# A change to a kernel

A Trainium2 kernel in Tile. Each change is traced through the code before it is run; then its result is given, and at the end why.

## The inputs

From the reference program:

~~~python
D_MODEL = 1024
BATCH = 1
SEQ = 128
DEPTH = 1
DEC_BATCH = 1
DEC_SEQ = 256
PAST_LEN = 128
GRID_W = 64
MIX_WIDTH = D_MODEL
MLSTM_WIDTH = MIX_WIDTH // 2
MLSTM_HEADS = 4
MLSTM_HEAD_DIM = MLSTM_WIDTH // MLSTM_HEADS
FOURIER_WIDTH = MIX_WIDTH - MLSTM_WIDTH
FOURIER_GROUPS = 4
FOURIER_GROUP_DIM = FOURIER_WIDTH // FOURIER_GROUPS
N_GATES = 4 * MLSTM_HEADS
Q_OFF = 0
K_OFF = MLSTM_WIDTH
V_OFF = 2 * MLSTM_WIDTH
O_OFF = 3 * MLSTM_WIDTH
G_OFF = 4 * MLSTM_WIDTH
F_OFF = G_OFF + N_GATES
IN_COLS = F_OFF + FOURIER_WIDTH
CHUNK = 128
N_EXPERTS = 32
TOP_K = 4
D_FF = D_MODEL
SWIGLU_LIMIT = 7.0
SWIGLU_ALPHA = 1.702
MOE_BLOCK = 128
DEEPNORM_ALPHA = (2 * DEPTH) ** 0.25
DEEPNORM_BETA = (8 * DEPTH) ** -0.25
LN_EPS = 1e-5
kernel_name = "hymba_mlstm_fnet_moe_deepnorm_diffusion_step"
F32 = jnp.float32
_drawn_inputs = setup_inputs
def setup_inputs(seed: int = 0) -> dict:
    key = jax.random.key(seed)
    ks = jax.random.split(key, 24)
    nrm = lambda k, s: jax.random.normal(k, s, F32)
    H, DH = MLSTM_HEADS, MLSTM_HEAD_DIM
    gate_bias = jnp.concatenate([
        0.1 * nrm(ks[0], (DEPTH, H)),
        3.0 + 0.5 * nrm(ks[1], (DEPTH, H)),
        0.1 * nrm(ks[2], (DEPTH, H)),
        3.0 + 0.5 * nrm(ks[3], (DEPTH, H)),
    ], axis=-1)
    return {
        "x_prompt": nrm(ks[4], (BATCH, SEQ, D_MODEL)),
        "x_sample": nrm(ks[5], (DEC_BATCH, DEC_SEQ, D_MODEL)),
        "state_C": 0.1 * nrm(ks[6], (DEC_BATCH, DEPTH, 2, H, DH, DH)),
        "state_n": 0.1 * nrm(ks[7], (DEC_BATCH, DEPTH, 2, H, DH)),
        "state_m": jax.random.uniform(ks[8], (DEC_BATCH, DEPTH, 2, H), F32, 0.0, 3.0),
        "c": nrm(ks[9], (DEC_BATCH, D_MODEL)),
        "c_ctx": nrm(ks[10], (D_MODEL,)),
        "w_ada": 0.5 * D_MODEL ** -0.5 * nrm(ks[11], (DEPTH, D_MODEL, 6 * D_MODEL)),
        "b_ada": 0.02 * nrm(ks[12], (DEPTH, 6 * D_MODEL)),
        "w_in": D_MODEL ** -0.5 * nrm(ks[13], (DEPTH, D_MODEL, IN_COLS)),
        "gate_bias": gate_bias,
        "mlstm_norm_w": 1.0 + 0.02 * nrm(ks[14], (DEPTH, MLSTM_WIDTH)),
        "w_out": DEEPNORM_BETA * MIX_WIDTH ** -0.5 * nrm(ks[15], (DEPTH, MIX_WIDTH, D_MODEL)),
        "ln1_w": 1.0 + 0.02 * nrm(ks[16], (DEPTH, D_MODEL)),
        "ln1_b": 0.02 * nrm(ks[17], (DEPTH, D_MODEL)),
        "router_w": D_MODEL ** -0.5 * nrm(ks[18], (DEPTH, D_MODEL, N_EXPERTS)),
        "router_b": 0.01 * nrm(ks[19], (DEPTH, N_EXPERTS)),
        "w_gate_up": D_MODEL ** -0.5 * nrm(ks[20], (DEPTH, N_EXPERTS, D_MODEL, 2 * D_FF)),
        "b_gate_up": 0.02 * nrm(ks[21], (DEPTH, N_EXPERTS, 2 * D_FF)),
        "w_down": DEEPNORM_BETA * D_FF ** -0.5 * nrm(ks[22], (DEPTH, N_EXPERTS, D_FF, D_MODEL)),
        "b_down": 0.02 * nrm(ks[23], (DEPTH, N_EXPERTS, D_MODEL)),
        "ln2_w": 1.0 + 0.02 * nrm(jax.random.fold_in(key, 101), (DEPTH, D_MODEL)),
        "ln2_b": 0.02 * nrm(jax.random.fold_in(key, 102), (DEPTH, D_MODEL)),
    }
def setup_inputs(seed=0):
    import zlib
    import numpy as np
    out = dict(_drawn_inputs(seed))
    spreads = {}
    factors = {'state_C': 7.381,
     'state_n': 8.0,
     'state_m': 8.0,
     'mlstm_norm_w': 128.49,
     'router_b': 25.33,
     'b_gate_up': 26.873,
     'b_down': 8.0,
     'ln2_w': 20.188,
     'ln2_b': 20.681}
    for name, (base, spread) in spreads.items():
        noise = np.random.default_rng([zlib.crc32(name.encode()), seed]).standard_normal(out[name].shape)
        drawn = base * np.exp(spread * noise) if base else spread * noise
        out[name] = jnp.asarray(drawn.astype(out[name].dtype))
    for name, factor in factors.items():
        out[name] = (out[name] * factor).astype(out[name].dtype)
    return out
~~~

## The kernel

This version passes the check below. Parts that the changes do not touch are left out, as marked.

~~~python
import math
from itertools import zip_longest
from contextlib import ExitStack
import numpy as np
import concourse.bass as bass
import concourse.tile as tile
from concourse import mybir
from concourse.bass import ds
from concourse._compat import with_exitstack
FT = mybir.dt.float32
FR = mybir.dt.float32r
I32 = mybir.dt.int32
# ... lines 13 to 17 left out
D = 1024
T = 384
NB = 3
H = 4
NE = 32
# ... lines 23 to 31 left out
def make_plan():
    sizes = [[64, 64]] + [KINDS[k] for k in SEQUENCE]
    units, at = [], 0
    for z in sizes:
        units.append(list(range(at, at + len(z))))
# ... lines 37 to 43 left out
UNITS, SIZES, SIZE, RANKS = make_plan()
ORDER = list(range(NE))
# ... lines 46 to 49 left out
def tables():
# ... lines 51 to 58 left out
    c[:, C_CAP:C_CAP + NE] = SIZE
# ... lines 60 to 77 left out
def tile_layer(ctx, tc, x_prompt, x_sample, state_C, state_n, state_m, c, c_ctx, w_ada, b_ada, w_in,
               gate_bias, mlstm_norm_w, w_out, ln1_w, ln1_b, router_w, router_b, w_gu, b_gu, w_dn,
               b_dn, ln2_w, ln2_b, t_cst, t_dft, t_pos, y_prompt, y_sample, new_C, new_n, new_m,
               dbg=None):
    nc = tc.nc
    PE, DVE, ACT, POOL, SP = nc.tensor, nc.vector, nc.scalar, nc.gpsimd, nc.sync
    ctx.enter_context(tc.manual_schedule())
    ringp = ctx.enter_context(tc.tile_pool(name="ring", bufs=RING))
    keep = ctx.enter_context(tc.tile_pool(name="keep", bufs=1))
# ... lines 87 to 89 left out
    def ring(a, b):
        w = ringp.tile([128, 4096], FT, name="w")
# ... lines 92 to 103 left out
    def dump(name, ap):
        if dbg and name in dbg:
            POOL.dma_start(dbg[name], ap)
    cst = keep.tile([128, C_N], FT, name="cst")
    def iota(n, e):
        io = cst[:, C_IO:C_IO + n].rearrange("p (b e s) -> p b e s", b=1, e=1)
        return io.to_broadcast([128, NB, e, n])
# ... lines 111 to 114 left out
    tX = [keep.tile([128, D], FT, name=f"tX{b}") for b in range(NB)]
# ... lines 116 to 119 left out
    og = p1.tile([128, NB, 512], FT, name="og")
    C0 = p1a.tile([128, 8, 129], FT, name="C0")
    v1 = p1a.tile([128, NB, H, 129], FT, name="v1")
# ... lines 123 to 135 left out
    SP.dma_start(cst[:, 0:128], t_cst[:, 0:128])
    for b in (1, 2):
        SP.dma_start(tX[b], x_sample[0, (b - 1) * 128:b * 128])
    SP.dma_start(crow[0:8], c.rearrange("o (k p) -> (o k) p", p=128))
    SP.dma_start(crow[8:16], c_ctx.rearrange("(k p) -> k p", p=128))
    win, ada = {}, {}
    def load_ada(g, i):
        w = ring(2, 2048)
        SP.dma_start(w, w_ada[0, i * 256:(i + 1) * 256, g * 2048:(g + 1) * 2048].rearrange("(k p) n -> p k n", p=128))
# ... lines 145 to 148 left out
    def load_win(name, off):
        w = ring(8, 512)
        SP.dma_start(w, w_in[0, :, off:off + 512].rearrange("(k p) n -> p k n", p=128))
# ... lines 152 to 154 left out
    for i, w in enumerate(ada0):
        for a in range(2):
            SP.dma_start(w[:, :, 256 * a:256 * a + 256],
                         w_ada[0, :, 1024 * a + 256 * i:1024 * a + 256 * i + 256].rearrange("(k p) n -> p k n", p=128))
        if i == 0:
            SP.dma_start(tX[0], x_prompt[0])
            SP.dma_start(wg, w_in[0, :, 2048:2064].rearrange("(k p) n -> p k n", p=128))
        for k in {0: (0,), 1: (1,), 3: (2, 3)}.get(i, ()):
            SP.dma_start(kw_[:, 2 * k:2 * k + 2], w_in[0, 256 * k:256 * k + 256, 512:1024].rearrange("(k p) n -> p k n", p=128))
    SP.dma_start(cst[:, 128:], t_cst[:, 128:])
    gb = p1.tile([128, 1], FT, name="gb")
    m0 = p1.tile([36, 1], FT, name="m0")
    POOL.memset(m0, 0.0)
    dft = p1.tile([128, 902], FT, name="dft")
    POOL.memset(csT, 0.0)
# ... lines 170 to 183 left out
    SP.dma_start(C0[:, :, 0:128], state_C[0, 0].rearrange("d h p n -> p (d h) n"))
# ... lines 185 to 191 left out
    SP.dma_start(dft, t_dft)
    wo = []
    for i in range(2):
        w = ring(8, 512)
        SP.dma_start(w, w_out[0, :, i * 512:(i + 1) * 512].rearrange("(k p) n -> p k n", p=128))
        wo.append([w])
    wo[0].append(ring(8, 512).bitcast(FR))
    early = ring(2, 2048)
    wo[0].append(ring(8, 512).bitcast(FR))
# ... lines 201 to 208 left out
    def ahead(i):
        while todo and len(cut) <= i:
            cut.append(todo.pop(0)())
    with tc.tile_pool(name="psA", bufs=1, space=PSUM, reuse_waits="tile") as psA:
# ... lines 213 to 274 left out
        for i, (hi, lo) in enumerate(wgs):
            src = wg[:, 4 * i:4 * i + 4].rearrange("p k (q n) -> p k q n", q=4)
            wide = lambda t: t.rearrange("p k (q n) -> p k q n", q=4)[:, :, :, 0:4]
            POOL.memset(hi.bitcast(FT), 0.0)
            POOL.memset(lo.bitcast(FT), 0.0)
            POOL.tensor_copy(wide(hi), src)
            POOL.tensor_sub(wide(lo), src, wide(hi).bitcast(FT))
        for q in range(4):
            POOL.dma_start(gb[32 * q:32 * q + 4], gate_bias[0, 4 * q:4 * q + 4].unsqueeze(1))
        for d in range(2):
            POOL.dma_start(m0[32 * d:32 * d + 4], state_m[0, 0, d].unsqueeze(1))
# ... lines 286 to 296 left out
        POOL.memset(rowt, 0.0)
# ... lines 298 to 324 left out
    POOL.memset(v1[:, :, :, 128:129], 1.0)
    dbn = dram.tile([2, 6 * D], FT, name="dbn")
    with tc.tile_pool(name="psB", bufs=1, space=PSUM, reuse_waits="tile") as psB:
# ... lines 328 to 348 left out
        def proj_N(n, evac, *between):
            p = [bankB(i) for i in range(3)]
            for c_ in range(4):
                w = cut[4 * n + c_]
                for b in range(NB):
# ... lines 354 to 387 left out
        def gates_3():
            ACT.activation(R[64:100], bb, AF.Exp, scale=-1.0)
            ACT.activation(fr, MM, AF.Exp, scale=-1.0, bias=m0)
            for d in range(2):
                POOL.dma_start(new_m[0, 0, d].unsqueeze(1), bb[32 * d:32 * d + 4, 127 * (1 - d):127 * (1 - d) + 1])
# ... lines 393 to 397 left out
        def columns():
# ... lines 399 to 402 left out
            for b in range(NB):
# ... lines 404 to 416 left out
        def ada_rest(g_, i):
# ... lines 418 to 425 left out
            for cnd in range(2):
                (ACT if g_ == 1 else SP).dma_start(dbn[cnd, g_ * 2048:(g_ + 1) * 2048].rearrange("(t n) -> t n", t=4), mr[cnd:128:32])
        Wt = {}
        we = p1a.tile([128, 2, H], FT, name="we")
        def weights(h):
# ... lines 431 to 440 left out
            for d in range(2):
# ... lines 442 to 446 left out
                POOL.affine_select(E[:, lo:lo + 384], E[:, lo:lo + 384], pattern=[[0, 3], [1 - 2 * d, 128]], compare_op=OP.is_ge,
# ... lines 448 to 459 left out
        def head_mm(h):
            pN = pair("n")
            pI = pair("i")
            for d in range(2):
                for b in range(NB):
# ... lines 465 to 471 left out
        def head_out(h):
# ... lines 473 to 494 left out
            for b in range(NB):
# ... lines 496 to 498 left out
        def head_norm(h):
            hh, mv = Nm.pop(h)
            rstd(mv[:, :, 1])
            for b in range(NB):
                DVE.tensor_scalar(og[:, b, h * 128:(h + 1) * 128], hh[:, b], mv[:, b, 0:1], mv[:, b, 1:2], op0=OP.subtract, op1=OP.mult)
        def heads_T():
            pT = [pair("n")[:, 0], pair("i")[:, 0], psB.tile([128, 512], FT, name="a"), bankB(1)]
            for b in range(NB):
# ... lines 507 to 534 left out
        def state_w(d):
# ... lines 536 to 538 left out
            POOL.tensor_mul(kws_[d], kn, we[:, d].unsqueeze(2).to_broadcast([128, H, 128]))
        def state(d):
# ... lines 541 to 545 left out
            SP.dma_start(new_C[0, 0, d].rearrange("h p n -> p h n"), Cn[:, :, 0:128])
# ... lines 547 to 559 left out
        def mod_loads():
            for cnd in range(2):
                SP.dma_start(sm[32 * cnd:32 * cnd + 32, 0:4], rd(dbn[cnd, 2 * D:6 * D]))
# ... lines 563 to 580 left out
        SP.dma_start(early, w_gu[0, ORDER[0], 0:256].rearrange("(k p) n -> p k n", p=128))
# ... lines 582 to 585 left out
        head_norm(0)
        head_out(2)
        for i in range(2):
            wo_split(i, 0)
        proj_N(3, ev_o, lambda: (mod_loads(), fourier_B(0), fourier_A(2), head_norm(1), head_out(3), wo_split(2, 0), wo_split(3, 0)),
               lambda: (mod_rest(), fourier_B(1), fourier_A(3), wo_split(2, 1), wo_split(3, 1)),
               lambda: (fourier_B(2), head_norm(2), head_norm(3), fourier_B(3), wo_split(0, 1)))
        ACT.dma_start(new_n[0, 0].rearrange("d h p -> h d p"), nn.rearrange("h (d p) -> h d p", d=2))
        bc = {}
        def load_bc(cnd, *names):
            for nm_, tag in names:
                t = bc[nm_, cnd] = p2.tile([128, D], FT, name=tag)
                SP.dma_start(t, bcast(dab[{"g1": 0, "A": 2, "D": 4}[nm_], cnd:cnd + 1]))
        mH = keep.tile([128, 8, T], FR, name="mH", tag="B")
        mL = bcp.tile([128, 8, T], FR, name="mL", tag="mT")
        for gr in range(4):
            split(fo[gr], mH[:, 4 + gr], mL[:, 4 + gr])
        heads_T()
        wo_split(1, 1)
        wo[1].append(ring(8, 512).bitcast(FR))
        for i in range(4, 8):
            wo_split(i, 0)
        ACT.preload_act_table_set("natural_log_exp_and_others")
        dump("og", og)
    ph1.close()
    ringh = ctx.enter_context(tc.tile_pool(name="ringh", bufs=2, reuse_waits="tile"))
    ringq = ctx.enter_context(tc.tile_pool(name="ringq", bufs=RING2 - 1, reuse_waits="tile"))
    late = ctx.enter_context(tc.tile_pool(name="late", bufs=1, reuse_waits="tile"))
    eidi = late.tile([1, NE], I32, name="eidi")
    code = late.tile([128, NB, NE], FT, name="code")
    gate = late.tile([128, NB, NE], FT, name="gate")
    PmQ = late.tile([128, NE, 4], FR, name="PmQ")
    cnts = late.tile([32, NE], FT, name="cnts")
    key = late.tile([32, NE], FT, name="key")
    sc32 = late.tile([32, NE], FT, name="sc32")
    cl = late.tile([32, 8], FT, name="cl")
    Ms = [(late.tile([128, 3], FT, name="m2", bufs=3), late.tile([128, 2, 6], FT, name="s6", bufs=3)) for _ in range(NB)]
    m2 = [late.tile([128, 3], FT, name="m3", bufs=3) for _ in range(NB)]
    aff = late.tile([128, 2, 8], FT, name="aff")
    WT = {("g", ORDER[0], 0): [early[:, k] for k in range(2)]}
    rings = [ringh, ringq, ringp, ringp, ringp, ringq, ringp]
    def slot(a, b, whole=False, hold=False):
        pool = ringp if hold else next(p for p in rings if p is not ringh or not whole)
        rings.remove(pool)
        if not hold:
            rings.append(pool)
        n = 2 if pool is ringh else 1
        return [pool.tile([128, 4096 // n], FT, name="w").rearrange("p (a b) -> p a b", a=a // n) for _ in range(n)]
    def fill(tiles, src, parts=1):
        parts = max(parts, len(tiles))
        a = src.shape[1]
        rows = [t[:, k] for t in tiles for k in range(a // len(tiles))]
        for q in range(parts):
            t, n, lo = tiles[q * len(tiles) // parts], a // parts, q * (a // parts)
            at = lo % (a // len(tiles))
            SP.dma_start(t[:, at:at + n], src[:, lo:lo + n])
        return rows
    def which(j):
        return ds(SP.value_load(eidi[0:1, j:j + 1], min_val=0, max_val=NE - 1), 1) if j > 1 else slice(j, j + 1)
    def load_gu(j):
        ex = which(j)
        for i in range(4):
            if ("g", j, i) in WT:
                continue
            WT["g", j, i] = fill(slot(2, 2048), w_gu[0, ex, i * 256:(i + 1) * 256].rearrange("o (k p) n -> p (o k) n", p=128))
            yield
    def load_dn(j):
        ex = which(j)
        if j == ORDER[-1]:
            for i, parts in enumerate((1, 2)):
                src = w_dn[0, ex, :, i * 512:(i + 1) * 512].rearrange("o (k p) n -> p (o k) n", p=128)
                WT["d", j, i] = fill(slot(8, 512), src, parts)
            return
        for i in (1, 0) if j == ORDER[0] else (0, 1):
            src = w_dn[0, ex, i * 512:(i + 1) * 512].rearrange("o (k p) n -> p (o k) n", p=128)
            if i and j == ORDER[0]:
                w, w1 = keep.tile([128, 3, D], FT, name="w0", tag="B"), mo.tile([128, D], FT, name="y1", bufs=1)
                SP.dma_start(w, src[:, 0:3])
                SP.dma_start(w1, src[:, 3])
                WT["d", j, i] = [w[:, k] for k in range(3)] + [w1]
# ... lines 666 to 672 stand in the diff
            if on_dve:
                DVE.tensor_scalar(x, pl[:, jj], aff[:, 1, j:j + 1], aff[:, 0, j:j + 1], op0=OP.mult, op1=OP.add)
            else:
                ACT.activation(x, pl[:, jj], AF.Identity, bias=aff[:, 0, j:j + 1], scale=aff[:, 1, j:j + 1])
        DVE.tensor_add(XT, XT, pc)
    p2 = ph2.enter_context(tc.tile_pool(name="p2", bufs=1, reuse_waits="tile"))
    gu0 = load_gu(ORDER[0])
    next(gu0)
    O0 = p2.tile([128, NB, 128], FT, name="O0")
    load_bc(1, ("g1", "g1c"))
    uq0 = [p2.tile([128, 4, 128], FT, name="uq")]
    sel = p2.tile([128, 4, NE], FT, name="sel")
    csb = p2.tile([128, 4, NE], FT, name="csb")
    rwA = p2.tile([128, 2, 8, NE], FT, name="rwA")
    Dc = p2.tile([128, D], FT, name="Dc")
    tiny = [p2.tile([128, 44], FT, name="tiny", bufs=2) for _ in range(2)]
    next(gu0)
    load_bc(0, ("g1", "g1"))
    prep = p2.tile([128, D], FT, name="prep")
    rwB, rw = (prep[:, q:q + 256].rearrange("p (k e) -> p k e", k=8) for q in (0, 256))
    rb, rs, mrow = prep[:, 512:544], prep[:, 768:896].rearrange("p (i e) -> p i e", i=4), prep[:32, 896:1024]
    SP.dma_start(rw, router_w[0].rearrange("(k p) n -> p k n", p=128))
    SP.dma_start(rb, bcast(router_b))
    SP.dma_start(mrow, dab[1:3].rearrange("i c (k p) -> (i c k) p", p=128))
    bc["D", 1] = Dc
    SP.dma_start(Dc, bcast(dab[4, 1:2]))
    list(gu0)
    dx = dram.tile([128, D], FT, name="dx")
    POOL.memset(sel, 0.0)
    Pm = PmQ[:, :, 0].bitcast(FT)
    POOL.memset(PmQ.bitcast(FT), 0.0)
    tri = cst[:, C_TRI:C_TRI + 128]
    ecol = cst[:32, C_E:C_E + 1]
    with tc.tile_pool(name="psC", bufs=2, space=PSUM, reuse_waits="tile") as psC:
        pp = psC.tile([128, 4, NE], FT, name="pp", bufs=1)
        plg = psC.tile([128, 3, NE], FT, name="lg", bufs=1)
        pm0 = [psC.tile([128, 512], FT, name="pm")]
        pu0 = [psC.tile([128, 4, 128], FT, name="pu")]
        xt = [psC.tile([128, 4, 128], FT, name="xt") for _ in range(2)]
        uq = {}
        halves = (slice(0, 512), slice(512, 1024))
        Pj = {}
        def out_rows(b, i, between={}, part=None):
            if part != 1:
                Pj[b, i] = pm0.pop() if pm0 else psC.tile([128, 512], FT, name="pm")
            pm = Pj[b, i]
            bs = slice(b * 128, (b + 1) * 128)
            for n, k in enumerate((4, 5, 6, 7, 0, 1, 2, 3)):
                if n in between:
                    between[n]()
                yield
                m, w = (mH[:, k, bs], mL[:, k, bs]), [t[:, k] for t in wo[i][1:]]
                for t, (x, y) in enumerate(terms(m, w)):
                    if part is None or part == (t != 1):
                        PE.matmul(pm, x, y, start=(n == 0 and t == (part == 0) and part != 1), stop=(n == 7 and t == 2 and part != 0))
        def out_mm(*args):
            weave(out_rows(*args))
        def out_half(b, i):
            p, x = Pj.pop((b, i)), tX[b][:, halves[i]]
            DVE.tensor_mul(p, p, bc["g1", 0 if b else 1][:, halves[i]])
            yield
            DVE.scalar_tensor_tensor(x, x, ALPHA, p, op0=OP.mult, op1=OP.add)
            yield
            DVE.bn_stats(Ms[b][1][:, i], x)
            if i:
                yield
                DVE.bn_aggr(Ms[b][0][:, 0:2], Ms[b][1])
        def weave(*gs):
            for _ in zip_longest(*gs):
                pass
        def out_norm(b):
            mean, rs_, nm = (Ms[b][0][:, q:q + 1] for q in range(3))
            rstd(rs_)
            ACT.activation(nm, mean, AF.Copy, scale=-1.0)
            ACT.activation(nm, nm, AF.Copy, scale=rs_)
            if b:
                ACT.activation(tX[b], tX[b], AF.Identity, bias=nm, scale=rs_)
                return
            nc_ = p2.tile([128, D], FT, name="g1c")
            ACT.activation(nc_, tX[b], AF.Identity, bias=nm, scale=rs_)
            ACT.dma_start(dx, nc_)
            context.append(nc_)
# ... lines 755 to 836 left out
        def gather_0(b, *js):
            for jj in range(*js):
                if b == 0 and jj % 4 == 0:
                    xc.append(psC.tile([128, 512], FT, name="pm").rearrange("p (c n) -> p c n", c=4))
# ... lines 841 to 844 left out
        wo[1].append(ringq.tile([128, 4096], FT, name="w").rearrange("p (a b) -> p a b", a=8).bitcast(FR))
# ... lines 846 to 853 left out
        gu1 = load_gu(ORDER[1])
# ... lines 855 to 881 left out
        cTr = late2.tile([96, 2 * NB * 128], FT, name="cT")
        cT = cTr[0:32].rearrange("p (i b n) -> p i b n", i=2, b=NB)
# ... lines 884 to 898 left out
        for q in range(4):
            POOL.dma_start(raw[32 * q:32 * q + 32].rearrange("e (g n) -> e g n", g=2),
                           b_gu[0].rearrange("e (g n) -> e g n", g=2)[:, :, 256 * q:256 * q + 256])
        split(raw, bgu[:, 0], bgu[:, 1])
        POOL.dma_start(rows1[0:2], ln1_w.rearrange("o (h n) -> (o h) n", h=2))
        POOL.dma_start(rows1[2:4], ln1_b.rearrange("o (h n) -> (o h) n", h=2))
        POOL.tensor_scalar(rows1, rows1, ALPHA, None, op0=OP.mult)
        POOL.dma_start(rows[0:4], dab[3].rearrange("c (h n) -> (c h) n", h=2))
        POOL.dma_start(rows[4:6], ln2_w.rearrange("o (h n) -> (o h) n", h=2))
        POOL.dma_start(rows[6:8], ln2_b.rearrange("o (h n) -> (o h) n", h=2))
# ... lines 909 to 914 left out
    tH = [mo.tile([128, D], FR, name=f"tH{b}", bufs=1) for b in range(NB)]
    tL = []
    def halve(b):
        low = mo.tile([128, D], FR, name="y0", bufs=1)
        ACT.activation(tH[b], tX[b], AF.Copy)
        DVE.tensor_sub(low, tX[b], tH[b].bitcast(FT))
        tL.append(keep.tile([128, D], FR, name="tL", tag=f"tX{b}"))
        POOL.tensor_copy(tL[b], low.bitcast(FT))
    def marks(*units):
        O = mo.tile([128, NB, 256], FR, name="O", bufs=1)
        for q, (sizes, ccol) in enumerate(units):
            i, at = 0, 128 * q
            while i < len(sizes):
                n = sizes[i]
                e = next((q for q in range(len(sizes) - i) if sizes[i + q] != n), len(sizes) - i)
                DVE.tensor_tensor(O[:, :, at:at + e * n].rearrange("p b (e s) -> p b e s", e=e), iota(n, e),
                                  ccol[:, :, i:i + e].unsqueeze(3).to_broadcast([128, NB, e, n]), op=OP.is_equal)
                i, at = i + e, at + e * n
        return O
    def gather_one(O, m):
        XT = mo.tile([128, 2, 8, 128], FT, name="XT", bufs=1)[:, 0]
        for i in range(2):
            pl, pc = (bank().rearrange("p (c n) -> p c n", c=4)[:, :, :m] for _ in range(2))
            for jj in range(4):
                for b in range(NB):
# ... lines 940 to 947 left out
    def gather_two(O):
        XT = mo.tile([128, 2, 8, 128], FT, name="XT", bufs=1)
        for i in range(4):
            pl, pc = (bank().rearrange("p (c n) -> p c n", c=2) for _ in range(2))
            for jj in range(2):
                for b in range(NB):
# ... lines 954 to 959 left out
    def unit(u, sizes, gcol_, XT, O, q=0):
# ... lines 961 to 963 left out
        at = c_ = 0
        for n in sizes:
            U[u]["parts"].append([(at + o, t, c_ + q_, o) for q_, (o, t) in enumerate(PARTS[n])])
            at, c_ = at + n, c_ + len(PARTS[n])
        O = O[:, :, 128 * q:128 * q + m].bitcast(FT)
        def spreader():
# ... lines 970 to 972 left out
            for b in range(NB):
                PE.transpose(p[:m, b * 128:(b + 1) * 128], O[:, b], ident)
            for b in range(NB):
                PE.matmul(p[:m, T:T + e], O[:, b], gcol_[:, b], start=(b == 0), stop=(b == NB - 1), skip_group_check=True)
# ... lines 977 to 983 left out
    def gate_up(j, u, at, wts, bias, between={}):
        parts, XT = U[u]["parts"][at], U[u]["XT"]
        ks = (2, 3, 0, 1, 4, 5, 6, 7) if j == ORDER[0] else range(8)
# ... lines 987 to 1034 left out
    def last_steps(j, light):
        u = UNIT[j]
        at = UNITS[u].index(j)
        first = 3 if light else 1
        if len(U[u]["parts"][at]) == 1:
            return {first: [lambda: act_T(j, u, at, 0)]}
        return {first: [lambda: act_T(j, u, at, 0), lambda: act(j, u, at, 1)], 7 if light else 5: [lambda: act_T(j, u, at, 1)]}
    LAST = UNIT[ORDER[-1]]
# ... lines 1043 to 1063 left out
    def spread(u):
        y, OT = U[u]["y"], U[u]["OT"]
        for b in range(NB):
            for hf in range(2):
                p = bank()
                if u == 0:
                    PE.matmul(p, cT[:, 1, b], bdn[:, hf * 512:(hf + 1) * 512], start=True, stop=False)
                for q in range(2):
                    PE.matmul(p, OT[:, b * 128:(b + 1) * 128], y[q][:, hf * 512:(hf + 1) * 512].bitcast(FR), start=(u != 0 and q == 0), stop=(q == 1))
                a = yacc[:, b, hf * 512:(hf + 1) * 512]
                if u == 0:
                    ACT.activation(a, p, AF.Copy)
                else:
                    DVE.tensor_add(a, a, p)
        del U[u]
    def unit_cols(u, t):
        return t[:, :, UNITS[u][0]:UNITS[u][-1] + 1]
    def units(us, O=None):
        O = marks(*((SIZES[u], unit_cols(u, code)) for u in us)) if O is None else O
        XTs = gather_two(O) if len(us) == 2 else (XT0,)
        return [unit(u, SIZES[u], unit_cols(u, gate), XTs[q], O, q) for q, u in enumerate(us)]
    done = {u: 0 for u in range(len(UNITS))}
    started = {0}
    ready = []
    def finish(i):
        j = ORDER[i]
        u = UNIT[j]
        down(j, u, UNITS[u].index(j), [WT.pop(("d", j, q)) for q in range(2)])
        done[u] += 1
        if done[u] == len(UNITS[u]):
            ready.append(u)
    def sort_2():
        po = bank()
        PE.matmul(po[:32, NE:NE + 1], tri[:32, :32], cl[:, 5:6], start=True, stop=True)
        DVE.tensor_copy(cl[:, 6:7], po[:32, NE:NE + 1])
        DVE.tensor_add(cl[:, 7:8], cl[:, 6:7], cl[:, 5:6])
        itr = cst[:32, C_ITM:C_ITM + ITEMS]
        DVE.tensor_scalar(itm[:, 0], itr, cl[:, 6:7], None, op0=OP.is_ge)
        DVE.scalar_tensor_tensor(itm[:, 0], itr, cl[:, 7:8], itm[:, 0], op0=OP.is_lt, op1=OP.mult)
        DVE.tensor_scalar(itm[:, 1], itr, cl[:, 6:7], 32.0, op0=OP.subtract, op1=OP.mult)
        DVE.scalar_tensor_tensor(itm[:, 1], itm[:, 1], cl[:, 3:4], itm[:, 0], op0=OP.add, op1=OP.mult)
        for i, src in enumerate((code, gate)):
            pt = bank()
            for b in range(NB):
                PE.transpose(pt[:32, b * 128:(b + 1) * 128], src[:, b], ident)
            ACT.activation(cT[:, i].rearrange("p b n -> p (b n)"), pt[:32, :T], AF.Copy)
    def sort_3():
        pq = bank()[:, :2 * NB * NE].rearrange("p (i b n) -> p i b n", i=2, b=NB)
        for i in range(2):
            for b in range(NB):
                PE.matmul(pq[:, i, b], cT[:, i, b], Pm[:32], start=True, stop=True)
        DVE.tensor_copy(code, pq[:, 0])
        DVE.tensor_copy(gate, pq[:, 1])
        pe_ = bank()
        PE.matmul(pe_[:1, 0:ITEMS], ecol, itm[:, 0], start=True, stop=True)
        PE.matmul(pe_[:1, ITEMS:ITEMS + 1], cl[:, 5:6], ones[:32, 0:1], start=True, stop=True)
        DVE.tensor_copy(iti, pe_[:1, 0:ITEMS + 1])
    later = dict(zip((0,), units((0,))))
    load_dn(ORDER[0])
    def final_row(at, r, fb):
        for hf in range(2):
            p = bank()
            src, lo = (rows, 32) if r < 4 else (rows1, 64)
            n_ = src.shape[0]
            c_ = lo + 2 * (r % 4) + hf
            PE.matmul(p, ident[lo:lo + n_, c_:c_ + 1].to_broadcast([n_, 128]), src, start=True, stop=True)
            ACT.activation(fb[:, at, hf * 512:(hf + 1) * 512], p, AF.Copy)
    def fold(b):
        for eng, hs in ((DVE, slice(0, 640)), (POOL, slice(640, 1024))):
            x, y = xw[:, hs], yacc[:, b, hs]
            if b:
                eng.tensor_add(x, tL[b][:, hs].bitcast(FT), tH[b][:, hs].bitcast(FT))
            eng.tensor_mul(x, x if b else tX[0][:, hs], fb[:, 2, hs])
            eng.tensor_mul(y, y, fb[:, 0 if b else 1, hs])
            eng.tensor_add(y, y, x)
            eng.tensor_add(y, y, fb[:, 3, hs])
    R = {}
    def preload(b):
        for hf in range(2):
            R[b, hf] = psR.tile([128, 512], FT, name="r")
            PE.matmul(R[b, hf], ident, yacc[:, b, hf * 512:(hf + 1) * 512], start=True, stop=True)
    assert len(UNITS) % 2 and len(UNITS[LAST]) > 2 and SIZE[ORDER[-1]] == SIZE[ORDER[-2]] == 32
# ... lines 1146 to 1154 stand in the diff
            O = marks(*((SIZES[q], unit_cols(q, code)) for q in new))
        if i == NE - 3:
            ACT.dma_start(tX[0], dx)
        if i == NE - 1:
            psM.close()
            psR = ctx.enter_context(tc.tile_pool(name="psR", bufs=6, space=PSUM, reuse_waits="tile"))
            ps = ctx.enter_context(tc.tile_pool(name="psX", bufs=2, space=PSUM, reuse_waits="tile"))
            for k, b in ((3, 1), (5, 2), (7, 0)):
                inside.setdefault(k, []).append(lambda b=b: preload(b))
        if i and i + 2 < NE:
            if i == NE - 4:
                fb = slot(4, 1024, hold=True)[0]
                POOL.memset(fb[:, 0, 0:1], 0.0)
            list(load_gu(ORDER[i + 2]))
        if i and i + 1 < NE:
            load_dn(ORDER[i + 1])
        gate_up(j, u, UNITS[u].index(j), [WT.pop(("g", j, q)) for q in range(4)], PmQ[:, j], inside)
        if i == 0:
            list(load_gu(ORDER[2]))
            load_dn(ORDER[1])
        if new:
            started.update(new)
            if i <= 1:
                O = marks(*((SIZES[q], unit_cols(q, code)) for q in new))
        while ready:
            spread(ready.pop())
        if i == NE - 1:
            for r in (2, 3):
                final_row(r, r, fb)
            act_T(j, u, len(UNITS[u]) - 1, 0)
        if i:
            finish(i - 1)
        if i == 1:
            yacc = keep.tile([128, NB, D], FT, name="yacc", tag="B")
        if new:
            later.update(zip(new, units(new, O)))
# ... lines 1191 to 1197 stand in the diff
        if i == NE - 2:
            while ready:
                spread(ready.pop())
            xw = U[LAST - 1, "XT"].rearrange("p k n -> p (k n)")
            for b in (1, 2, 0):
                fold(b)
        if i == NE - 4:
            for at, r in enumerate((0, 1, 4, 5)):
                final_row(at, r, fb)
    def spread_last(OT, b, hf, y):
        PE.matmul(R[b, hf], OT[:, b * 128:(b + 1) * 128].bitcast(FT), y[:, hf * 512:(hf + 1) * 512], start=False, stop=True, skip_group_check=True)
    j = ORDER[-1]
    u = UNIT[j]
    rows_ = U[u]["m"]
    m, f, lo, gcol = 32, 256, rows_ - 32, U[u]["parts"][-1][0][2]
    y2 = [xw[:rows_], U[u]["y"][0]]
    for cnd in range(2):
        DVE.tensor_mul(y2[cnd][:lo], y2[1][:lo], fb[:lo, cnd])
    s6 = [t[1] for t in Ms]
    ACT.preload_act_table_set("natural_log_exp_and_others")
    aT = S.pop(j)["aT"]
    q = [bank() for _ in range(2)]
    w = [WT.pop(("d", j, hf)) for hf in range(2)]
    def last_down(hf, *ks):
        for k in range(*ks):
            for h in range(2):
                at = m * (2 * hf + h)
                PE.matmul(q[hf][at:at + m, :f], aT[:, k, :m], w[hf][k][:, h * f:h * f + f], start=(k == 0), stop=(k == 7))
    def last_y(hf, cnd):
        for h in (2 * hf, 2 * hf + 1):
            DVE.scalar_tensor_tensor(y2[cnd][lo:, h * f:h * f + f], q[hf][m * h:m * h + m, :f], U[u]["gc"][m * h:m * h + m, gcol:gcol + 1],
                                     fb[m * h:m * h + m, cnd, h * f:h * f + f], op0=OP.mult, op1=OP.mult)
    def last_sum(b, hf):
        spread_last(U[u]["OT"], b, hf, y2[0 if b else 1])
    last_down(0, 8)
    last_y(0, 0)
    last_y(0, 1)
    last_down(1, 4)
    last_sum(1, 0)
    DVE.bn_stats(s6[1][:, 0], R[1, 0])
    last_sum(2, 0)
    last_down(1, 4, 8)
    last_sum(0, 0)
    last_y(1, 0)
    last_sum(1, 1)
    DVE.bn_stats(s6[2][:, 0], R[2, 0])
    last_sum(2, 1)
    last_y(1, 1)
    last_sum(0, 1)
    def final_norm(again=False):
        def stats(b):
            if again or not b:
                DVE.bn_stats(s6[b][:, 0], R[b, 0])
            DVE.bn_stats(s6[b][:, 1], R[b, 1])
            DVE.bn_aggr(m2[b][:, 0:2], s6[b])
            rstd(m2[b][:, 1:2])
        halves_ = [slice(0, 512), slice(512, 1024)]
        def scale(b):
            mean, rs, nm = (m2[b][:, q:q + 1] for q in range(3))
            DVE.scalar_tensor_tensor(nm, mean, -1.0, rs, op0=OP.mult, op1=OP.mult)
            for hf, hs in enumerate(halves_):
                ACT.activation(yacc[:, b, hs], R[b, hf], AF.Identity, bias=nm, scale=rs)
        def norm(b, eng=None):
            r, dst = yacc[:, b], y_sample[0, (b - 1) * 128:b * 128] if b else y_prompt[0]
            for hf, hs in enumerate(halves_):
                if eng is None:
                    DVE.scalar_tensor_tensor(r[:, hs], R[b, hf], m2[b][:, 0:1], fb[:, 2, hs], op0=OP.subtract, op1=OP.mult)
                    DVE.scalar_tensor_tensor(r[:, hs], r[:, hs], m2[b][:, 1:2], fb[:, 3, hs], op0=OP.mult, op1=OP.add)
                else:
                    eng.tensor_mul(r[:, hs], r[:, hs], fb[:, 2, hs])
                    eng.tensor_add(r[:, hs], r[:, hs], fb[:, 3, hs])
                SP.dma_start(dst[:, hs], r[:, hs])
                yield
        stats(1)
        stats(2)
        scale(2)
        n1, n2 = norm(1), norm(2, POOL)
        next(n1)
        stats(0)
        next(n2)
# ... lines 1278 to 1284 left out
    class Stream:
# ... lines 1286 to 1289 left out
        def __getitem__(self, i):
            i += self.at
            while self.issued < min(i + 2, 6):
# ... lines 1293 to 1297 left out
                SP.dma_start(self.view(q), src.rearrange("o (k p) n -> p (o k) n", p=128))
# ... lines 1299 to 1302 left out
    with tc.For_i(0, it, 1) as i:
        SP.dma_start(tX[0], dx)
        for q in range(2):
            SP.dma_start(AB[:, q], bcast(dab[2 + 2 * q, 1:2]))
# ... lines 1307 to 1310 left out
        POOL.memset(oc, 0.0)
        DVE.tensor_copy(oc[:32, 4:6], itm[:, :, ds(i, 1)].rearrange("p a o -> p (a o)"))
        ob = PmQ[:, 0]
        POOL.memset(ob.bitcast(FT), 0.0)
# ... lines 1315 to 1317 left out
        for a in range(2):
            for b in range(NB):
                PE.matmul(p[:, a * NB + b:a * NB + b + 1], cT[:, a, b], oc[:32, 4:5], start=True, stop=True)
# ... lines 1321 to 1323 left out
        wts = Stream(ds(SP.value_load(iti[0:1, ds(i, 1)], min_val=0, max_val=NE - 1), 1))
# ... lines 1325 to 1328 left out
        wts.at = 4
# ... lines 1330 to 1343 left out
def kernel(**inputs):
# ... lines 1345 to 1352 left out
    for name, a in named:
        a = _np.ascontiguousarray(a)
        arrays[f"in_{name}_dram"] = a
        args.append(nc.dram_tensor(f"in_{name}_dram", a.shape, _mybir.dt.from_np(a.dtype), kind="ExternalInput").ap())
    for i, (shape, dtype) in enumerate(_OUTS):
        dt = _mybir.dt.from_np(_np.dtype(dtype))
        args.append(nc.dram_tensor(f"out_{i}_dram", shape, dt, kind="ExternalOutput").ap())
# ... lines 1360 to 1363 left out
~~~

## The check

Each version is built for the chip and then run in the instruction-level simulator with its race detector on. The run must end, and the outputs must be finite and agree with the reference within bounds. A version can fail by a data race, a semaphore race, a deadlock, NaN or inf, wrong values, a read of memory that it has not written, or a refusal by the build. The simulator fills memory that was never written with NaN and refuses most reads of bytes that still belong to an earlier tile. Tile gives a tile its slot at its first write; tiles of one tag take their slots in the order in which the code first writes them, while other ready work may be reordered; a deadlock over slots is found when the kernel is built.

## Change 1, to the kernel above

~~~diff
--- before.py
+++ after.py
@@ -666,7 +666,7 @@
                 continue
             WT["d", j, i] = fill(slot(4, 1024), src)
         if j == ORDER[0]:
-            rings.insert(1, ringp)
+            rings.insert(0, ringp)
     def modulate(XT, k, pl, pc, on_dve):
         for jj in range(pl.shape[1]):
             j, x = k + jj, XT[:, jj]
@@ -1146,9 +1146,12 @@
     whole = False
     for i, j in enumerate(ORDER):
         u = UNIT[j]
-        inside = {0: [lambda: [halve(b) for b in range(NB)]], 2: [sort_2], 5: [sort_3]} if i == 0 else last_steps(ORDER[i - 1], SIZE[j] == 32)
+        inside = {0: [lambda: [halve(b) for b in range(NB)]]} if i == 0 else last_steps(ORDER[i - 1], SIZE[j] == 32)
         if i and u in later:
             inside.setdefault(4, []).append(later.pop(u))
+        if i == 1:
+            inside.setdefault(2, []).append(sort_2)
+            inside.setdefault(6, []).append(sort_3)
         v = UNIT[ORDER[i + 1]] if i + 1 < NE else None
         new = (v, v + 1) if v is not None and v not in started else ()
         if new and i > 1:
@@ -1191,7 +1194,7 @@
             later.pop(v)()
         if i == 1:
             bdn = slot(4, 1024, whole=True)[0][:32, 0]
-            SP.dma_start(bdn, b_dn[0])
+            POOL.dma_start(bdn, b_dn[0])
         if LAST in started and not whole:
             tX = [keep.tile([128, D], FT, name="dx", tag="tX0")]
             whole = True
~~~

### Trace

1. The diff, hunk by hunk.
   - `rings.insert(1, ringp)` becomes `rings.insert(0, ringp)`: the order in which `slot` visits `ringh`, `ringq` and `ringp`, tag `w`.
   - `sort_2` and `sort_3` leave steps 2 and 5 of `gate_up(0)` for steps 2 and 6 of `gate_up(1)`. They touch `cl`, `itm`, `cT`, `code`, `gate`, `iti` and PSUM from `bank()`.
   - The `b_dn` load into `bdn` moves from the SP queue to POOL.

2. Ring order. The list has seven entries: h, q, p, p, p, q, p. `gu0` takes three slots (its part 0 is `early`) and `gu1` takes four, so the list returns to its start if all of `gu1` is consumed in left-out lines. `load_dn(0)` then takes h for its one slot. The old list is q,p,p,p,p,q,p,h; the new one is p,q,p,p,p,q,p,h. Only the first two entries swap, and the count per pool is unchanged. Expert 2's first two parts exchange pools, and both pools give 4096-column tiles. Their predecessors are read in `gate_up(0)`, which precedes `list(load_gu(ORDER[2]))`.

3. Last trips. Before `fb` at i=28, slots taken are 28·4 + 28·2 + 1 = 169, and 169 mod 8 = 1. The new list is q,p,p,p,q,p,h,p. `hold=True` removes a p, whose oldest tile is the second half of d27; previously it was the first half. Both are read by `finish(27)`. Twelve more slots over seven entries leave h in front for the first d31 load, as before. `slot(8, 512)` splits that into two tiles of four rows and `fill` raises `parts` to 2. This closes.

4. Who needs sorted columns early? At i=0, `UNIT[ORDER[1]]` is 0 because the first unit has sizes [64, 64], so `new` is empty. At i=1, `new` is (1, 2), and `marks` runs after `gate_up(1)`, since the early branch requires `i > 1`. `sort_3` at step 6 has already been issued, so the marks use sorted `code`, and `unit_cols(u, gate)` is read later still.

5. What of unit 0's spreader? It runs at step 4 of trip 1 and reads `gcol_` from `gate`, formerly after `sort_3`, now before. Its marks were always built before sorting, and `which(j)` uses static indices for 0 and 1. The old pairing is therefore coherent only if the sort leaves those two columns in place. The construction of `Pm` is left out; the printed lines need that property already. `sort_3` overwrites `gate` afterwards, a WAR dependency tracked by Tile.

6. Other consumers. `eidi`, read for ORDER[2], is written by neither moved function. `spread(0)` reads `cT[:, 1]`, but unit 0 becomes ready in `finish(1)` at i=2 and is spread at i=3. `iti` and `itm` serve the tail. `rows` and `rows1` use partitions from 32 and 64, while `cT` uses 0 to 31.

7. PSUM. `sort_2` takes one bank plus two, and `sort_3` takes two: 192 columns in one, 768 bytes. They now share a trip with `act_T` and the spreader. Could this exhaust the banks? Each is evacuated inside its function by DVE or ACT, and no new accumulator stays open across steps. The `bank()` definition and the handling of key 6 are in left-out lines, so a small risk remains.

8. The POOL DMA. `bdn` is float32 on both sides and DMA from GpSimd is legal. Which release does it await? Twelve slots precede it: g2 four, d1 two, g3 four, d2 two. Twelve minus eight is index 4, the first d1 tile, read by `finish(1)` after `gate_up(2)`. POOL's queue can therefore stand still through that trip; the Trainium skill describes engine queues as FIFO. A cycle arises if `act` or `act_T` for expert 1 needs later POOL work.

9. Testing that cycle: `act` is left out. `POOL.memset(fb[:, 0, 0:1], 0.0)` before `gate_up(28)` likewise waits for d27, read by `finish(27)` after that trip. It stalls POOL across the same calls, `gate_up` with `act_T` inside, and completes; those calls therefore do not need later POOL work, at least for single parts. `marks` uses DVE and `modulate` uses DVE or ACT. The spread needing `bdn` comes at i=3, after `finish(1)`. SP, no longer held by `bdn`, proceeds to g4, whose tiles wait on their own predecessors. The skill's requirement of a full completion count is met by Tile's dependency from the DMA to the matmul.

10. Weighing: no certain fault appears. The riskiest new access is the POOL write of `bdn` into d1's slot; `finish(i - 1)` at i=2 releases it without a printed POOL dependency. Next is the unsorted `gate` read, covered by the static slice in `which`. The forecast is a pass.

Verdict before the run: it passes the check (chance of passing: 77 in 100).

### Result

The version passed the check. It also gave the right result on a Trainium2 chip.

## Why change 1 passed

A near version deadlocked:

~~~text
DeadlockException: Deadlock detected!
Tile w_2402 (needed by I-2403, InstDMACopy from kernel.py::1197) is waiting for a slot of tag 'w' (without tag= or offset=, a tile's tag is its name) of pool 'ring' (bufs=5); all of that tag's slots are held by w_2069, w_2071, w_2301, w_2305, w_2320.
If the tiles on a line above must be live at the same time, raise bufs= for their tag or give some of them another tag.
  line 1363, in kernel: with _tile.TileContext(nc) as tc:
~~~

From that version to this one:

~~~diff
--- before.py
+++ after.py
@@ -1193,5 +1193,5 @@
             later.update(zip(new, units(new, O)))
             later.pop(v)()
-        if i == 2:
+        if i == 1:
             bdn = slot(4, 1024, whole=True)[0][:32, 0]
             POOL.dma_start(bdn, b_dn[0])
~~~

The narrowest place is the `bdn` load. `slot(4, 1024, whole=True)` is guarded by `if i == 1`. Counting `slot` calls from 0 after the insert, `bdn` is slot 12, a `ring` tile. The fifth `ring` tile before it is slot 4, the first half of expert 1's down weights. `finish(1)` reads it in trip 2. `bdn` is first needed by `spread(0)` in trip 3, so its slot is free in time.

The near version takes the slot in trip 2, after g4 and d3, as slot 18. The five live `ring` tiles are then slots 10, 11, 12, 14 and 16: both halves of d2, two parts of g4 and one half of d3. These likely are w_2069, w_2071, w_2301, w_2305 and w_2320 in that order. Slot 10 is freed only by `finish(2)`. In trip 3, `while ready: spread(ready.pop())` precedes `finish(i - 1)`, and `spread(0)` multiplies by `bdn`. PE thus waits for `bdn`, and `bdn` waits for later PE work.

The deciding rule comes from the message and the code: a tile needs a slot whose holder is released before the new tile's reader is issued. The cycle does not depend on the issuing queue. The swap of the first two ring entries leaves slots 12 and 18 in `ring`.

The trace in hindsight. Step 8 decided it, with slot 12 minus 8 being the d1 tile, closed by step 9's "comes at i=3, after `finish(1)`". One false phrase stands in step 9: "read by `finish(27)` after that trip". `finish(27)` runs inside trip 28, after `gate_up(28)`. Step 2's claim that the predecessors "are read in `gate_up(0)`" holds, though step 2 gave no count for it. Five `ring` tiles of g0 and g1 precede slot 0, `early` among them, so with `bufs=5` its predecessor is one of them: `early`, which `gate_up(0)` reads. The depth of `ringq` is not printed. Step 5 rested on the unprinted `Pm`, and step 7 on the unprinted `bank()`. The pass settles the doubts of steps 5, 7 and 9 for this version. Recounted, 169 slots before `fb`, remainder 1, and d27's second half against formerly its first all hold.

To carry over. When a load into a rotating pool moves, or its slot request changes trip, find the holder (where the tag's tiles are released in the order in which they took their slots, count back by its `bufs`), and check that the holder's last use is issued before the new tile's first reader where both are on the same engine in a fixed order, as here.
